# A change to a kernel

A Trainium2 kernel in Tile. Each change is traced through the code before it is run; then its result is given, and at the end why.

## The inputs

From the reference program:

~~~python
D_MODEL = 1024
BATCH = 1
SEQ = 256
DEPTH = 2
N_MIXERS = 2
N_A_LAYERS = (DEPTH + 1) // 2
N_B_LAYERS = DEPTH // 2
N_VRES = max(N_B_LAYERS - 1, 0)
D_FF = 2816
CHUNK = 128
D_SGU = 2 * D_MODEL
SGU_GROUPS = 16
SGU_GROUP_DIM = D_SGU // SGU_GROUPS
RWKV_HEAD = 64
RWKV_HEADS = D_MODEL // RWKV_HEAD
DECAY_LORA = 64
AAA_LORA = 64
MV_LORA = 32
GATE_LORA = 160
GN_EPS = 64e-5
LN_EPS = 1e-5
DN_ALPHA = (2 * DEPTH) ** 0.25
DN_BETA = (8 * DEPTH) ** -0.25
kernel_name = "hybrid_sgu_rwkv7_macaron_deepnorm"
_first_inputs = setup_inputs
_narrow_inputs = setup_inputs
~~~

The reference program's inputs, by name, type and shape:

~~~text
x: float32 [1, 256, 1024]
ln_g: float32 [2, 3, 1024]
ln_b: float32 [2, 3, 1024]
ffn_w_in: float32 [2, 2, 1024, 5632]
ffn_w_out: float32 [2, 2, 2816, 1024]
sgu_w_in: float32 [1, 1024, 4096]
sgu_b_in: float32 [1, 4096]
sgu_ln_g: float32 [1, 2048]
sgu_ln_b: float32 [1, 2048]
sgu_w_sp: float32 [1, 16, 128, 128]
sgu_b_sp: float32 [1, 16, 128]
sgu_w_out: float32 [1, 2048, 1024]
rwkv_mu: float32 [1, 6, 1024]
rwkv_w_rkv: float32 [1, 3, 1024, 1024]
rwkv_w0: float32 [1, 1024]
rwkv_w1: float32 [1, 1024, 64]
rwkv_w2: float32 [1, 64, 1024]
rwkv_a0: float32 [1, 1024]
rwkv_a1: float32 [1, 1024, 64]
rwkv_a2: float32 [1, 64, 1024]
rwkv_v0: float32 [0, 1024]
rwkv_v1: float32 [0, 1024, 32]
rwkv_v2: float32 [0, 32, 1024]
rwkv_g1: float32 [1, 1024, 160]
rwkv_g2: float32 [1, 160, 1024]
rwkv_k_k: float32 [1, 1024]
rwkv_k_a: float32 [1, 1024]
rwkv_r_k: float32 [1, 16, 64]
rwkv_gn_g: float32 [1, 1024]
rwkv_gn_b: float32 [1, 1024]
rwkv_w_o: float32 [1, 1024, 1024]
~~~

## The kernel

This version passes the check below. Parts that the changes do not touch are left out, as marked.

~~~python
import contextlib
import math
import numpy as np
import concourse.bacc as bacc
import concourse.bass as bass
import concourse.tile as tile
from concourse import mybir
from concourse.bass_utils import run_bass_kernel_spmd
F32 = mybir.dt.float32
F32R = mybir.dt.float32r
AF = mybir.ActivationFunctionType
ALU = mybir.AluOpType
AX = mybir.AxisListType
# ... lines 14 to 18 left out
P = 128
# ... lines 20 to 23 left out
ALPHA = 4 ** 0.25
LN_EPS = 1e-5
GN_EPS = 64e-5
KAPPA = math.exp(-0.5)
NH = 16
LOAD_AHEAD = 8
# ... lines 30 to 36 stand in the diff
    same = (i[:, None] // 64) == (i[None, :] // 64)
    tri = (same & (i[:, None] <= i[None, :])).astype(np.float32)
    trix = (same & (i[:, None] < i[None, :])).astype(np.float32)
    s, t = (i % 64)[:, None], np.arange(64)[None, :]
    mask = np.concatenate([(s < t), (s <= t)], 1).astype(np.float32)
    cone = ((i[:, None] // 64) == np.arange(2)[None, :]).astype(np.float32)
    return {
        "c_ident": np.eye(P, dtype=np.float32),
        "c_tri": tri, "c_trix": trix, "c_mask": mask, "c_cone": cone,
        "c_eye32": np.eye(32, dtype=np.float32).reshape(1, 1024),
    }
class Stream:
# ... lines 49 to 55 stand in the diff
        self.units.append(parts)
        return len(self.units) - 1
    def free(self, now, v):
        shut = min((i for i in self.shut if i > now), default=1 << 30)
        n = N_W + (N_WX if self.ext and self.last[v] < shut else 0)
        for d in range(n):
            t = (self.turn + d) % n
            u = self.ring[t]
# ... lines 64 to 72 stand in the diff
            self.loaded.append(t)
    def advance(self, now, ahead, upto=None):
# ... lines 75 to 99 stand in the diff
    def __init__(self, tc, aps, pools):
        self.tc, self.nc, self.a = tc, tc.nc, aps
        self.__dict__.update(pools)
# ... lines 103 to 108 stand in the diff
        self.n = 0
        self.first = {}
    def extra(self, kind):
        if self.ext:
            self.ext.close()
        self.ext = contextlib.ExitStack()
        pool = self.ext.enter_context(self.tc.tile_pool(name="ext" + kind, bufs=1, reuse_waits="tile"))
        self.ws.ext = pool if kind == "w" else None
        self.xpool = pool if kind == "s" else None
    def op(self, fn, *keys):
        self.ops.append((fn, keys, self.ahead))
    def flush(self):
        if self.late:
            self.op(self.late)
        self.late = None
    def after(self, inst, other):
        self.tc.add_manual_dep(inst.ins, other.ins.name, NOSYNC, reason="slot")
    def w(self, key):
        return self.ws.get(self.uid[key])
    def run(self):
        for i, (_, keys, _) in enumerate(self.ops):
# ... lines 130 to 137 stand in the diff
    def s4(self, name, dt=F32, x=False):
        self.n += 1
        if x:
            return self.xpool.tile([P, 1024], dt, tag="s4x", name=f"{name}_{self.n}", bufs=2 * N_WX)
        return self.sp.tile([P, 1024], dt, tag="s4", name=f"{name}_{self.n}")
    def small(self, name, shape, dt=F32, bufs=2):
        return self.sm.tile(shape, dt, tag=name, name=name, bufs=1 if name in ONCE or name[-1] in "01" else bufs)
    def bank(self, pool, tag, name):
        return pool.tile([P, 512], F32, tag=tag, name=name)
    def mmb(self):
        return self.bank(self.mmp, "mm", "mm")
    def tpb(self):
        return self.bank(self.tp, "tp", "tp")
    def accb(self):
        return self.bank(self.accp, "acc", "acc")
    def mm3(self, out, lh, ll, rh, rl, start, stop):
        mm = self.nc.tensor.matmul
        i = mm(out, lhsT=lh, rhs=rh, start=start, stop=False)
        mm(out, lhsT=lh, rhs=rl, start=False, stop=False)
        mm(out, lhsT=ll, rhs=rh, start=False, stop=stop)
        return i
    def split(self, h, l, src):
        self.nc.scalar.copy(h, src)
        self.nc.vector.tensor_tensor(l, src, h.bitcast(F32), op=ALU.subtract)
# ... lines 162 to 181 left out
    def rsqrt(self, v, w):
        rs = self.small("rs", [P, w])
        self.nc.gpsimd.tensor_tensor(rs, v, self.mhalf[:, :w], op=ALU.pow)
        return rs
# ... lines 186 to 195 left out
        nc.vector.scalar_tensor_tensor(out, y, rs, b, op0=ALU.mult, op1=ALU.add)
    def layer_norm(self, acc, x, c, gb):
        nc = self.nc
        y = self.s4("y")
        st = self.small("st", [P, 2, 6])
        for n in range(2):
            s = slice(n * 512, n * 512 + 512)
            nc.vector.scalar_tensor_tensor(y[:, s], acc[n], c, x[:, s], op0=ALU.mult, op1=ALU.add)
            nc.vector.bn_stats(st[:, n, :], y[:, s])
        mv, rs = self.moments(st, LN_EPS / (ALPHA * ALPHA))
        xn = self.s4("x")
        for n in range(2):
            s = slice(n * 512, n * 512 + 512)
            self.affine(y[:, s], mv, rs, gb[0][:, s], gb[1][:, s], xn[:, s])
        return xn
    def proj(self, ps, m, xs, key, us):
        for u in us:
            h, l = self.w((key, u))
            for k in range(2):
# ... lines 215 to 221 stand in the diff
        w = 512 // len(cols)
        for u in range(4):
            parts = []
            for i, c in enumerate(cols):
                parts.append((
                    lambda t, i=i, w=w: t.rearrange("p (k g f) -> p k g f", k=2, f=w)[:, :, i, :],
                    v[:, 2 * u:2 * u + 2, c:c + w]))
            self.defs[key, u] = parts
    def keys(self, key):
        return [(key, u) for u in range(4)]
    def def_rows(self, key, src):
        self.defs[key] = [(lambda t: t, src)]
    def proj_both(self, key, xs, done, between=None):
        st = {}
        def go(m, us):
            def f():
                if m not in st:
                    st[m] = self.mmb()
                self.proj(st[m], m, xs()[m], key, us)
                if us[-1] == 3:
                    done(m, st[m])
            return f
        for i, (us, m) in enumerate((([0, 1], 0), ([0, 1], 1), ([2, 3], 0), ([2, 3], 1))):
            for fn in (between or {}).get(i, ()):
                self.op(fn)
            self.op(go(m, us), *[(key, u) for u in us])
    def proj_seq(self, key, m, xs, done, between=None):
        st = {}
        def go(us):
            def f():
                if not st:
                    st[0] = self.mmb()
                self.proj(st[0], m, xs()[m], key, us)
                if us[-1] == 3:
                    done(m, st[0])
            return f
        for i in range(2):
# ... lines 259 to 265 stand in the diff
        for c in range(NB):
            self.def_cols((tag, "i", c), win, [c * 256, DFF + c * 256])
            for k in range(2):
                r = (2 * c + k) * P
                self.def_rows((tag, "o", c, k), wout[r:r + P, :])
        st = {"xs": [None, None], "h": {}, "hT": {}, "n": [0, 0]}
        def cm(m):
            def f():
                st["xs"][m] = self.to_cm(S["x"][m])
            return f
        def start():
            st["acc"] = [[self.accb() for n in range(2)] for m in range(2)]
        def done(c):
            def f(m, ps):
                if c not in st["h"]:
                    st["h"][c] = self.s4("h")
                hb = st["h"][c]
                o = m * 512
                nc.scalar.activation(hb[:, o + 256:o + 512], ps[:, 0:256], AF.Silu)
                nc.vector.tensor_tensor(hb[:, o:o + 256], hb[:, o + 256:o + 512], ps[:, 256:512], op=ALU.mult)
            return f
# ... lines 287 to 298 left out
        def O(c, m):
            def f():
                t = st["hT"][c]
                n0 = st["n"][m]
                us = [self.w((tag, "o", c, k)) for k in range(2)]
                for n in range(2):
                    s = slice(n * 512, n * 512 + 512)
                    for k in range(2):
                        wh, wl = us[k]
# ... lines 308 to 312 left out
        def ln(m):
            def f():
                S["x"][m] = self.layer_norm(st["acc"][m], S["x"][m], 0.5 / ALPHA, st["gb"])
            return f
        def gb():
            st["gb"] = self.load_gb(i, 2 * j)
        xs = lambda: st["xs"]
        if not self.late:
            self.ahead = 0
        self.op(start)
        self.op(cm(0))
        self.ahead = AHEAD
        self.flush()
        self.proj_seq((tag, "i", 0), 0, xs, done(0))
        self.proj_seq((tag, "i", 1), 0, xs, done(1), {1: [cm(1)]})
        self.proj_seq((tag, "i", 0), 1, xs, done(0))
        self.proj_seq((tag, "i", 1), 1, xs, done(1))
        self.op(T(0))
# ... lines 331 to 336 stand in the diff
            self.op(T(c - 1))
            if c >= 2 and c < NB - 1:
                O(c - 2, 0)
                O(c - 2, 1)
        L = NB - 1
        O(L - 2, 0)
        self.op(T(L))
        O(L - 1, 0)
        O(L, 0)
        self.ahead = AHEAD
        self.op(ln(0))
        O(L - 2, 1)
        O(L - 1, 1)
        O(L, 1)
        self.late = ln(1)
    def sgu(self, S):
# ... lines 353 to 361 left out
        st = {"xs": [None, None], "p": {}, "pT": {}, "u": {}, "n": [0, 0], "bc": {}}
        def cm(m):
            def f():
                st["xs"][m] = self.to_cm(S["x"][m])
            return f
        def start():
            st["v"] = [[self.s4("vz") for h in range(2)] for m in range(2)]
            st["bv"] = [self.bcast(bin_[DSGU + h * D:DSGU + (h + 1) * D], "bv") for h in range(2)]
            st["vst"] = [self.small(f"vst{m}", [P, 4, 6]) for m in range(2)]
# ... lines 371 to 387 left out
        def vdone(p):
            def f(m, ps):
                h, s = p // 2, slice((p % 2) * 512, (p % 2) * 512 + 512)
                v = st["v"][m][h][:, s]
                nc.vector.tensor_tensor(v, ps, st["bv"][h][:, s], op=ALU.add)
                nc.scalar.activation(v, v, AF.Gelu)
                nc.vector.bn_stats(st["vst"][m][:, p, :], v)
            return f
        def vln(m, h):
            def f():
                if h == 0:
                    st["vmom", m] = self.moments(st["vst"][m], LN_EPS)
                mv, rs = st["vmom", m]
                v = st["v"][m][h]
                self.affine(v, mv, rs, st["g"][h], st["b"][h], v)
            return f
        def wspT(h):
            def f():
                def evac(q, ps):
                    nc.scalar.copy(st["wT"][h][:, q * 512:q * 512 + 512], ps)
                self.transpose8(st["wsp"][h], evac)
# ... lines 409 to 425 left out
        def M(p):
# ... lines 427 to 442 left out
            def f():
                for m in range(2):
                    ps = self.tpb()
                    for i in range(4):
                        nc.tensor.transpose(ps[:, i * P:i * P + P], st["u"][p, m][:, i * P:i * P + P], self.ident)
                    t = self.s4("pT", F32R)
                    self.split(t[:, 0:512], t[:, 512:1024], ps)
                    st["pT"][p, m] = t
            return f
        def O(p, i, m):
            def f():
                t = st["pT"][p, m]
                n0 = st["n"][m]
                wh, wl = self.w(("so", 4 * p + i))
# ... lines 457 to 462 left out
        def ln(m):
            def f():
                S["x"][m] = self.layer_norm(st["acc"][m], S["x"][m], 1.0 / ALPHA, st["gb"])
            return f
        def gb():
            st["gb"] = self.load_gb(0, 1)
        xs = lambda: st["xs"]
# ... lines 470 to 480 left out
        self.ahead = 99
        self.proj_both(("sv", 3), xs, vdone(3), {1: [bspT]})
        self.ahead = AHEAD
# ... lines 484 to 497 left out
        self.ahead = 99
# ... lines 499 to 507 left out
        self.ahead = AHEAD
# ... lines 509 to 511 left out
        for i in range(4):
            O(3, i, 1)
        self.late = ln(1)
    def rwkv(self, S):
        nc = self.nc
        a = {k[5:]: v for k, v in self.a.items() if k.startswith("rwkv_")}
        V, G, A = nc.vector, nc.gpsimd, nc.scalar
        mm = nc.tensor.matmul
        for n in range(3):
            for h in range(2):
                self.def_cols(("rw", n, h), a["w_rkv"][0, n], [h * 512])
        for k in range(8):
            self.def_rows(("rwo", k), a["w_o"][0, k * P:(k + 1) * P, :])
# ... lines 525 to 537 stand in the diff
            V.tensor_copy(muT, ps[:, :48])
            wm = self.s4("w1a1m")
            wm4 = wm.rearrange("p (k i e) -> p k i e", k=8, i=2)
            for k in range(8):
                for i in range(2):
# ... lines 543 to 553 stand in the diff
                t = self.s4("g1")
                nc.sync.dma_start(t[:, :640].rearrange("p (k e) -> p k e", k=4),
                                  a["g1"][0, q * 512:q * 512 + 512, :].rearrange("(k p) e -> p k e", p=P))
                st["g1"].append(t)
        def lora_g2():
            t = self.s4("g2")
            nc.sync.dma_start(t, a["g2"][0, 0:P, :])
            t2 = self.s4("g2b")
            nc.sync.dma_start(t2[:32, :], a["g2"][0, P:160, :])
            st["g2"] = (t, t2)
        def params(*names):
            def f():
                for n in names:
                    src = a[n][0].rearrange("h j -> (h j)") if n == "r_k" else a[n][0]
                    st[n] = self.bcast(src, n)
            return f
        def cm(m):
            def f():
# ... lines 572 to 574 left out
                x3 = xf.rearrange("p (k t) -> p k t", k=8)
# ... lines 576 to 585 left out
        def mix(n, m, out, after=None):
            for k in range(8):
                s = slice(k * P, k * P + P)
                i = V.scalar_tensor_tensor(out[:, s], st["xx"][m][:, s], st["mu"][:, n * 8 + k:n * 8 + k + 1],
                                           st["xf"][m][:, s], op0=ALU.mult, op1=ALU.add)
                if k == 0 and after is not None:
                    self.after(i, after)
        def mix_hl(n, m, after=None):
# ... lines 594 to 602 left out
        def lora1(m):
# ... lines 604 to 616 left out
        def lora2_w(m):
# ... lines 618 to 626 left out
        def lora2_a(m):
# ... lines 628 to 636 left out
        def decay(m):
# ... lines 638 to 658 left out
        def kdone(h):
            def f(m, ps):
                if h == 0:
                    st["kk"][m], st["kp"][m] = self.s4("kk"), self.s4("kp")
                s = slice(h * 512, h * 512 + 512)
                V.tensor_tensor(st["kk"][m][:, s], ps, st["k_k"][:, s], op=ALU.mult)
                A.copy(st["kp"][m][:, s], ps)
            return f
        heads = lambda t: t.rearrange("p (h j) -> p h j", j=64)
        per_head = lambda t, n=NH: t.unsqueeze(2).broadcast_to([P, n, 64])
        def kprep(m):
            def f():
                kk, kp, at = st["kk"][m], st["kp"][m], st["a"][m]
# ... lines 672 to 679 left out
                V.scalar_tensor_tensor(t, at, -1.0, st["k_a"], op0=ALU.add, op1=ALU.mult)
                V.scalar_tensor_tensor(kp, t, 1.0, kp, op0=ALU.add, op1=ALU.mult)
                V.tensor_tensor(at, at, kk, op=ALU.mult)
            return f
        lo, hi = slice(0, 64), slice(64, 128)
        def zb(m):
            def f():
                kk, bt = st["kk"][m], st["a"][m]
                Ep, Em, Ex = st["E"][m]
                V.scalar_tensor_tensor(kk, kk, -1.0, Ex, op0=ALU.mult, op1=ALU.mult)
                V.tensor_tensor(bt, bt, Em, op=ALU.mult)
                st["Z", m], st["B", m] = kk, bt
            return f
        def kb(m):
# ... lines 694 to 701 stand in the diff
                G.dma_start(k0[hi, :], bn[lo, :])
                if m == 0:
                    k1 = self.s4("KB")
                    st["KB"][1] = k1
                    G.dma_start(k1[hi, :], kn[hi, :])
                    G.dma_start(k1[lo, :], bn[hi, :])
            return f
        def rdone(h):
            def f(m, ps):
                if h == 0:
                    st["R"][m] = (st["E"][m][0], self.small(f"bonus{m}", [P, NH]))
                R, bo = st["R"][m]
                rk = self.s4("rk")[:, 0:512]
                s = slice(h * 512, h * 512 + 512)
                V.tensor_tensor(R[:, s], ps, st["E"][m][0][:, s], op=ALU.mult)
                V.tensor_tensor(rk, ps, st["kp"][m][:, s], op=ALU.mult)
                V.tensor_tensor(rk, rk, st["r_k"][:, s], op=ALU.mult)
                V.tensor_reduce(bo[:, h * 8:h * 8 + 8], heads(rk), axis=AX.X, op=ALU.add)
            return f
# ... lines 721 to 733 stand in the diff
                if z == 0:
                    st["ZR", m] = [self.s4("ZR", x=True) for q in range(2)]
                src = st["R"][m][0] if z else st["Z", m]
                def evac(q, ps):
                    A.copy(st["ZR", m][q].rearrange("p (b c z t) -> p b c z t", b=4, c=2, z=2)[:, :, :, z, :],
# ... lines 739 to 741 left out
        def cm_kb(m, i):
            def f():
                if i == 1:
                    st["KBT", m] = [self.s4("KBT") for q in range(2)]
# ... lines 746 to 752 left out
        def masked(out, ps, mask):
            n = mask.shape[1]
            V.tensor_tensor(out.rearrange("p (h t) -> p h t", t=n), ps.rearrange("p (h t) -> p h t", t=n),
                            mask.unsqueeze(1).broadcast_to([P, 512 // n, n]), op=ALU.mult)
        def ab(m):
            def f():
                t = self.s4("Aab")
                st["Aab", m] = t
                for c in range(2):
                    ps = self.tpb()
                    for pr in range(8):
                        for e in range(2):
                            pp = slice(e * 64, e * 64 + 64)
                            o = (pr % 4) * 256 + c * P
                            ob = o + 64 * (1 - c)
                            mm(ps[pp, pr * 64:pr * 64 + 64], lhsT=st["KBT", m][pr // 4][pp, ob:ob + 64],
                               rhs=st["ZR", m][pr // 4][pp, o:o + 64], start=True, stop=True,
                               tile_position=(e * 64, e * 64))
                    masked(t[:, c * 512:c * 512 + 512], ps, self.mask[:, 0:64])
                t3 = t.rearrange("p (b z) -> p b z", z=64)
                for blk in range(2):
                    for e in range(2):
                        b0 = blk * 64 + e * 32 + m * 16
                        r0 = e * 64 + blk * 32
# ... lines 777 to 828 stand in the diff
                ps = self.tpb()
                for b in range(16):
                    for e in range(2):
                        r0, q0 = e * 64, e * 64 + 32
                        mm(ps[q0:q0 + 32, b * 32:b * 32 + 32], lhsT=st["Aab", m][r0:r0 + 32, b * 64 + 32:b * 64 + 64],
                           rhs=st["G"][r0:r0 + 32, (m * 16 + b) * 32:(m * 16 + b) * 32 + 32], start=True, stop=True,
                           tile_position=(r0, q0))
                for e in range(2):
                    q0 = e * 64 + 32
                    A.copy(Q[q0:q0 + 32, m * 512:m * 512 + 512], ps[q0:q0 + 32, :])
            for m in range(2):
                ps = self.tpb()
# ... lines 841 to 848 left out
                    V.tensor_copy(st["Hf"][m].rearrange("p (b t) -> p b t", t=64)[d0:d0 + 32, :, 32:64],
                                  ps[d0:d0 + 32, :].rearrange("p (b t) -> p b t", t=32))
        par = lambda h: slice((h % 2) * 64, (h % 2) * 64 + 64)
        col = lambda h: slice((h // 2) * 64, (h // 2) * 64 + 64)
        class Chunk:
# ... lines 854 to 864 left out
            def vu(c_, h, rows=slice(None)):
                return st["VU"][c_.ch][rows, h * 64:h * 64 + 64]
            def av(c_):
# ... lines 868 to 871 left out
            def x(c_):
# ... lines 873 to 878 left out
                X = c_.X = self.small("X", [P, 512])
                A.copy(X[:, 0:256], ps[:, 0:256])
                V.tensor_copy(X[:, 256:512], ps[:, 256:512])
            def rs(c_):
# ... lines 883 to 899 left out
            def s(c_):
# ... lines 901 to 904 left out
                S1 = st["S", c_.ch + 1] = self.small("S", [P, 512])
                wc = st["wc"][:, :, c_.ch].unsqueeze(2).broadcast_to([P, 8, 64])
                s3, p3 = S1.rearrange("p (b i) -> p b i", b=8), ps.rearrange("p (b i) -> p b i", b=8)
                if c_.ch:
                    V.tensor_tensor(S1, ps, st["S", c_.ch], op=ALU.add)
                    V.tensor_tensor(s3, s3, wc, op=ALU.mult)
                else:
                    V.tensor_tensor(s3, p3, wc, op=ALU.mult)
            def y(c_):
                for h in range(NH):
                    mm(st["Y"][c_.m][h % 2][c_.vh, col(h)], lhsT=c_.at(h, 1, slice(None)), rhs=c_.vu(h),
# ... lines 916 to 923 stand in the diff
                       start=k == 0, stop=k == 7)
                gs = self.small(f"gs{m}", [P, 160])
                A.activation(gs, ps[:, :160], AF.Sigmoid)
                ps = self.tpb()
                nc.tensor.transpose(ps[:, 0:P], gs[:, 0:P], self.ident)
                nc.tensor.transpose(ps[0:32, P:2 * P], gs[:, P:160], self.ident)
                gT = self.small(f"gT{m}", [P, 2 * P])
                A.copy(gT[:, 0:P], ps[:, 0:P])
# ... lines 932 to 972 stand in the diff
                st["o"][m] = self.to_cm(st["on", m])
                st["acc", m] = [self.accb() for n in range(2)]
            return f
        def O(k, m):
            def f():
                h, l = st["o"][m]
                wh, wl = self.w(("rwo", k))
                for n in range(2):
# ... lines 981 to 987 stand in the diff
            return f
# ... lines 989 to 1089 stand in the diff
        pools = dict(
            cp=pool("cp", 1), sm=pool("sm", 3),
            wraw=pool("wraw", N_RAW), wwh=pool("wwh", N_W), wwl=pool("wwl", N_W), sp=pool("sp", N_S4),
# ... lines 1093 to 1095 left out
        for n in ("ident", "tri", "trix", "mask"):
# ... lines 1097 to 1100 left out
        nc.vector.memset(b.mhalf, -0.5)
        b.cone = pools["cp"].tile([P, 2], F32, name="cone")
        nc.sync.dma_start(b.cone, a["c_cone"])
# ... lines 1104 to 1109 stand in the diff
        S = {"x": []}
        es.enter_context(tc.manual_schedule(engines=ENG))
        for m in range(2):
# ... lines 1113 to 1131 stand in the diff
    arrays = {k: v for k, v in arrays.items() if v.size}
    arrays.update(consts())
    nc = bacc.Bacc("TRN2", target_bir_lowering=False, num_devices=1)
# ... lines 1135 to 1143 left out
~~~

## The check

Each version is built for the chip and then run in the instruction-level simulator with its race detector on. The run must end, and the outputs must be finite and agree with the reference within bounds. A version can fail by a data race, a semaphore race, a deadlock, NaN or inf, wrong values, a read of memory that it has not written, or a refusal by the build. The simulator fills memory that was never written with NaN and refuses most reads of bytes that still belong to an earlier tile. Tile gives a tile its slot at its first write; tiles of one tag take their slots in the order in which the code first writes them, while other ready work may be reordered; a deadlock over slots is found when the kernel is built.

## Change 1, to the kernel above

~~~diff
--- before.py
+++ after.py
@@ -30,7 +30,7 @@
 SPLIT_AHEAD = 5
 NOSYNC = mybir.DependencyInfo(mybir.DependencyClass.NoSync, mybir.DependencyReason.DATA)
 ONCE = {"mu", "muT", "bsp", "bspT", "wc"}
-N_RAW, N_W, N_WX, N_S4 = 4, 5, 5, 22
+N_RAW, N_W, N_WX, N_S4 = 4, 4, 6, 22
 AHEAD = 4
 def consts():
     i = np.arange(P)
@@ -49,7 +49,7 @@
     def __init__(self, tc, raw, wh, wl):
         self.tc, self.nc, self.raw, self.wh, self.wl = tc, tc.nc, raw, wh, wl
         self.units, self.loaded, self.done = [], [], []
-        self.last, self.shut = {}, []
+        self.last, self.shut, self.native = {}, [], set()
         self.ext, self.turn, self.top = None, 0, -1
         self.ring = [None] * (N_W + N_WX)
     def add(self, parts):
@@ -64,9 +64,12 @@
             if u is None or self.last[u] <= now:
                 return t
         return None
-    def load(self, u):
-        while len(self.loaded) <= u:
+    def load(self, now):
+        while len(self.loaded) < len(self.units):
             v = len(self.loaded)
+            o = v - N_RAW
+            if o >= 0 and (len(self.done) <= o or o in self.native and self.last[o] > now):
+                break
             t = self.raw.tile([P, 1024], F32, tag="raw", name=f"raw{v}")
             for view, src in self.units[v]:
                 self.nc.sync.dma_start(view(t), src)
@@ -75,25 +78,27 @@
         nc = self.nc
         self.top = max(self.top, -1 if upto is None else upto)
         n = len(self.units)
-        while len(self.done) < min(n, self.top + 1 + ahead):
+        self.load(now)
+        while len(self.done) < min(n, self.top + 1 + ahead, len(self.loaded)):
             u = len(self.done)
+            raw = self.loaded[u]
+            if u in self.native:
+                self.done.append((raw, None))
+                continue
             t = self.free(now, u)
             if t is None:
-                assert upto is None or upto < u, "no place for a weight unit"
                 break
-            x = t >= N_W
-            hp, lp = (self.ext, self.ext) if x else (self.wh, self.wl)
+            hp, lp = (self.ext, self.ext) if t >= N_W else (self.wh, self.wl)
             self.ring[t] = u
             self.turn = t + 1
-            self.load(u)
             h = hp.tile([P, 1024], F32R, tag=f"wh{t}", name=f"wh{u}", bufs=1)
             l = lp.tile([P, 1024], F32R, tag=f"wl{t}", name=f"wl{u}", bufs=1)
-            raw = self.loaded[u]
             nc.scalar.copy(h, raw)
             nc.vector.tensor_tensor(l, raw, h.bitcast(F32), op=ALU.subtract)
             self.loaded[u] = None
             self.done.append((h, l))
-            self.load(min(n - 1, u + N_RAW))
+            self.load(now)
+        assert upto is None or upto < len(self.done), "no place for a weight unit"
     def get(self, i):
         return self.done[i]
 class Builder:
@@ -103,6 +108,8 @@
         self.ws = Stream(tc, self.wraw, self.wwh, self.wwl)
         self.ext = self.late = None
         self.ahead = AHEAD
+        self.native = set()
+        self.rst = None
         self.ops = []
         self.uid = {}
         self.defs = {}
@@ -130,8 +137,10 @@
             for k in keys:
                 if k not in self.uid:
                     self.uid[k] = self.ws.add(self.defs[k])
+                    if k[0] in self.native:
+                        self.ws.native.add(self.uid[k])
                 self.ws.last[self.uid[k]] = i
-        self.ws.load(N_RAW - 1)
+        self.ws.load(-1)
         for i, (fn, keys, ahead) in enumerate(self.ops):
             self.ws.advance(i - 1, ahead, max((self.uid[k] for k in keys), default=None))
             fn()
@@ -215,7 +224,10 @@
                 kk = 2 * u + k
                 s = slice(k * 512, k * 512 + 512)
                 c = slice(kk * P, kk * P + P)
-                i = self.mm3(ps, xs[0][:, c], xs[1][:, c], h[:, s], l[:, s], kk == 0, kk == 7)
+                if l is None:
+                    i = self.nc.tensor.matmul(ps, lhsT=xs[:, c], rhs=h[:, s], start=kk == 0, stop=kk == 7)
+                else:
+                    i = self.mm3(ps, xs[0][:, c], xs[1][:, c], h[:, s], l[:, s], kk == 0, kk == 7)
                 self.first.setdefault(key, i)
     def def_cols(self, key, src, cols):
         v = src.rearrange("(k p) f -> p k f", p=P)
@@ -259,7 +271,7 @@
             for fn in (between or {}).get(i, ()):
                 self.op(fn)
             self.op(go([2 * i, 2 * i + 1]), (key, 2 * i), (key, 2 * i + 1))
-    def ffn(self, i, j, S):
+    def ffn(self, i, j, S, hooks=()):
         nc = self.nc
         win, wout = self.a["ffn_w_in"][i, j], self.a["ffn_w_out"][i, j]
         tag = f"f{i}{j}"
@@ -331,6 +343,8 @@
         for c in range(2, NB):
             if c == 4:
                 self.op(gb)
+            if c in (6, 8) and hooks:
+                self.op(hooks[c == 8])
             if c >= NB - 2:
                 self.ahead = 99
             self.proj_both((tag, "i", c), xs, done(c))
@@ -525,13 +539,21 @@
         st = {"xs": {}, "E": {}, "kk": [None, None], "kp": [None, None], "a": [None, None],
               "R": [None, None], "KB": [None] * 4, "KBT": {}, "A": {}, "VU": [None] * 4, "vb": [None, None],
               "sg": [None, None], "Y": {}, "o": {}, "xf": [None, None], "xx": [None, None]}
-        def start():
-            mu = self.small("mu", [48, P])
+        def loads():
+            mu = st["mu"] = self.small("mu", [48, P])
             nc.sync.dma_start(mu, a["mu"][0].rearrange("n (k p) -> (n k) p", p=P))
-            w = self.s4("w1a1")
+            w = st["w1a1"] = self.s4("w1a1")
             w4 = w.rearrange("p (k i e) -> p k i e", k=8, i=2)
             for i, n in enumerate(("w1", "a1")):
                 nc.sync.dma_start(w4[:, :, i, :], a[n][0].rearrange("(k p) e -> p k e", p=P))
+            for n, b0 in (("w2", "w0"), ("a2", "a0")):
+                t = self.s4(n)
+                nc.sync.dma_start(t[:64, :], a[n][0])
+                nc.sync.dma_start(t[64:65, :], a[b0])
+                st[n] = t
+        def start():
+            mu, w = st["mu"], st["w1a1"]
+            w4 = w.rearrange("p (k i e) -> p k i e", k=8, i=2)
             ps = self.tpb()
             nc.tensor.transpose(ps[:, :48], mu, self.ident[:48, :48])
             muT = self.small("muT", [P, 48])
@@ -543,11 +565,6 @@
                     c = (3 + i) * 8 + k
                     A.activation(wm4[:, k, i, :], w4[:, k, i, :], AF.Copy, scale=muT[:, c:c + 1])
             st["mu"], st["w1a1"] = muT, (w, wm)
-            for n, b0 in (("w2", "w0"), ("a2", "a0")):
-                t = self.s4(n)
-                nc.sync.dma_start(t[:64, :], a[n][0])
-                nc.sync.dma_start(t[64:65, :], a[b0])
-                st[n] = t
         def lora_g():
             st["g1"] = []
             for q in range(2):
@@ -694,8 +711,7 @@
             def f():
                 kn, bn = st["E"][m][1], st["B", m]
                 st["K", m] = kn
-                i = V.tensor_tensor(kn, st["kp"][m], kn, op=ALU.mult)
-                self.after(i, self.first["rw", 0, 1])
+                V.tensor_tensor(kn, st["kp"][m], kn, op=ALU.mult)
                 k0 = self.s4("KB")
                 st["KB"][2 * m] = k0
                 G.dma_start(k0[lo, :], kn[lo, :])
@@ -721,13 +737,30 @@
         def vdone(h):
             def f(m, ps):
                 if h == 0:
-                    st["VU"][2 * m], st["VU"][2 * m + 1], st["vb"][m] = self.s4("VU"), self.s4("VU"), self.s4("vb")
-                s = slice(h * 512, h * 512 + 512)
-                A.copy(st["VU"][2 * m][0:64, s], ps[0:64, :])
-                A.copy(st["VU"][2 * m + 1][64:128, s], ps[64:128, :])
-                vb = st["vb"][m][:, s]
-                V.tensor_tensor(heads(vb), heads(ps), per_head(st["R"][m][1][:, h * 8:h * 8 + 8], 8), op=ALU.mult)
-                V.tensor_tensor(vb, vb, st["gn_b"][:, s], op=ALU.add)
+                    st["vb"][m] = self.s4("vb", x=True)
+                A.copy(st["vb"][m][:, h * 512:h * 512 + 512], ps)
+            return f
+        def vu(m):
+            def f():
+                for c in range(2):
+                    t = st["VU"][2 * m + c] = self.s4("VU")
+                    r = slice(c * 64, c * 64 + 64)
+                    A.copy(t[r, :], st["vb"][m][r, :])
+            return f
+        def bonus(m):
+            def f():
+                vb = st["vb"][m]
+                V.tensor_tensor(heads(vb), heads(vb), per_head(st["R"][m][1]), op=ALU.mult)
+                V.tensor_tensor(vb, vb, st["gn_b"], op=ALU.add)
+            return f
+        def stash(m):
+            def f():
+                G.dma_start(self.dX[m], S["x"][m])
+            return f
+        def unstash(m):
+            def f():
+                S["x"][m] = self.s4("x")
+                nc.sync.dma_start(S["x"][m], self.dX[m])
             return f
         def cm_zr(m, z):
             def f():
@@ -777,52 +810,63 @@
                         G.dma_start(self.dA[b0:b0 + 16].rearrange("b s t -> s b t"),
                                     t3[r0:r0 + 32, :, blk * 32:blk * 32 + 32])
             return f
-        def scores(m):
-            def f():
-                for c in range(2):
-                    ch = 2 * m + c
+        def scores(m, c, q):
+            def f():
+                ch = 2 * m + c
+                if q == 0:
                     st["A"][ch] = [self.s4("A", x=m == 0) for e in range(2)]
-                    for q in range(2):
-                        ps = [self.tpb() for e in range(2)]
-                        for i in range(4):
-                            for e in range(2):
-                                pp = slice(e * 64, e * 64 + 64)
-                                o = i * 256 + c * P
-                                mm(ps[e][:, i * P:i * P + P], lhsT=st["KBT", m][q][pp, o:o + P],
-                                   rhs=st["ZR", m][q][pp, o:o + P], start=True, stop=True)
-                        for e in range(2):
-                            masked(st["A"][ch][e][:, q * 512:q * 512 + 512], ps[e], self.mask)
-            return f
-        def inverse():
-            Mt, Ht, Tt = self.s4("M"), self.s4("H"), self.small("T1", [P, 256])
-            nc.sync.dma_start(Ht, a_eye.partition_broadcast(P))
-            G.dma_start(Mt, self.dA.rearrange("b s t -> b (s t)"))
-            M3, H3 = (t.rearrange("p (s t) -> p s t", s=32) for t in (Mt, Ht))
-            for s in range(31):
+                ps = [self.tpb() for e in range(2)]
+                for i in range(4):
+                    for e in range(2):
+                        pp = slice(e * 64, e * 64 + 64)
+                        o = i * 256 + c * P
+                        mm(ps[e][:, i * P:i * P + P], lhsT=st["KBT", m][q][pp, o:o + P],
+                           rhs=st["ZR", m][q][pp, o:o + P], start=True, stop=True)
+                for e in range(2):
+                    masked(st["A"][ch][e][:, q * 512:q * 512 + 512], ps[e], self.mask)
+            return f
+        def inv_load():
+            st["M"], st["H"] = self.s4("M"), self.s4("H")
+            nc.sync.dma_start(st["H"], a_eye.partition_broadcast(P))
+            G.dma_start(st["M"], self.dA.rearrange("b s t -> b (s t)"))
+        def inv_step(s):
+            def f():
+                if s == 0:
+                    st["T1"] = self.small("T1", [P, 256])
+                M3, H3 = (st[k].rearrange("p (s t) -> p s t", s=32) for k in "MH")
                 n = 31 - s
-                hv, tv = H3[:, 0:s + 1, s + 1:32], Tt[:, :(s + 1) * n].rearrange("p (s t) -> p s t", t=n)
+                hv, tv = H3[:, 0:s + 1, s + 1:32], st["T1"][:, :(s + 1) * n].rearrange("p (s t) -> p s t", t=n)
                 V.tensor_tensor(tv, H3[:, 0:s + 1, s:s + 1].broadcast_to([P, s + 1, n]),
                                 M3[:, s:s + 1, s + 1:32].broadcast_to([P, s + 1, n]), op=ALU.mult)
                 V.tensor_tensor(hv, hv, tv, op=ALU.add)
-            G.dma_start(self.dH.rearrange("b s t -> b (s t)"), Ht)
+            return f
+        def inv_out():
+            Mt, Ht = st["M"], st["H"]
+            M3, H3 = (t.rearrange("p (s t) -> p s t", s=32) for t in (Mt, Ht))
+            q = nc.sync
+            q.dma_start(self.dH.rearrange("b s t -> b (s t)"), Ht)
             last = V.tensor_copy(M3[0:64], H3[0:64].rearrange("p s t -> p t s"))
-            G.dma_start(self.dG.rearrange("b s t -> b (s t)"), Mt[0:64, :])
             Hf = [self.s4("Hf", x=True) for m in range(2)]
-            Gt = self.s4("G")
-            st["Hf"], st["G"] = Hf, Gt
-            for e in range(2):
-                G.dma_start(Gt.rearrange("p (b t) -> p b t", t=32)[e * 64:e * 64 + 32],
-                            self.dG[e * 32:e * 32 + 32].rearrange("b s t -> s b t"))
             for m in range(2):
                 z = V.memset(Hf[m], 0.0)
                 self.after(z, last)
-                for blk in range(2):
-                    for e in range(2):
-                        b0 = blk * 64 + e * 32 + m * 16
-                        r0 = e * 64 + blk * 32
-                        G.dma_start(
-                            Hf[m].rearrange("p (b t) -> p b t", t=64)[r0:r0 + 32, :, blk * 32:blk * 32 + 32],
-                            self.dH[b0:b0 + 16].rearrange("b s t -> s b t"))
+            q.dma_start(self.dG.rearrange("b s t -> b (s t)"), Mt[0:64, :])
+            Gt = self.s4("G")
+            st["Hf"], st["G"] = Hf, Gt
+            def back(blk, e):
+                for m in range(2):
+                    b0 = blk * 64 + e * 32 + m * 16
+                    r0 = e * 64 + blk * 32
+                    q.dma_start(
+                        Hf[m].rearrange("p (b t) -> p b t", t=64)[r0:r0 + 32, :, blk * 32:blk * 32 + 32],
+                        self.dH[b0:b0 + 16].rearrange("b s t -> s b t"))
+            for e in range(2):
+                back(1, e)
+            for e in range(2):
+                q.dma_start(Gt.rearrange("p (b t) -> p b t", t=32)[e * 64:e * 64 + 32],
+                            self.dG[e * 32:e * 32 + 32].rearrange("b s t -> s b t"))
+            for e in range(2):
+                back(0, e)
         def offdiag():
             Q = self.s4("Q")
             for m in range(2):
@@ -916,8 +960,7 @@
                        start=h < 2 and c_.ch == 0, stop=True, tile_position=(0, c_.c * 64), skip_group_check=True)
         def lora_g1(m):
             def f():
-                t = self.s4("mix")
-                mix(5, m, t)
+                t = st["mg", m]
                 ps = self.tpb()
                 for k in range(8):
                     mm(ps[:, :160], lhsT=t[:, k * P:k * P + P], rhs=st["g1"][k // 4][:, (k % 4) * 160:(k % 4) * 160 + 160],
@@ -932,41 +975,52 @@
                 A.copy(gT[0:32, P:2 * P], ps[0:32, P:2 * P])
                 st["gT", m] = gT
             return f
-        def gate(m):
+        def mixg(m):
+            def f():
+                st["mg", m] = self.s4("mix")
+                mix(5, m, st["mg", m])
+            return f
+        def mixv(m):
+            def f():
+                st["xs"][2, m] = self.s4("mix", x=True)
+                mix(2, m, st["xs"][2, m])
+            return f
+        def gate(m, n):
             def f():
                 gT = st["gT", m]
-                g = st["g", m] = self.s4("g")
-                for n in range(2):
-                    s = slice(n * 512, n * 512 + 512)
-                    ps = self.mmb()
-                    mm(ps, lhsT=gT[:, 0:P], rhs=st["g2"][0][:, s], start=True, stop=False)
-                    mm(ps, lhsT=gT[0:32, P:2 * P], rhs=st["g2"][1][:32, s], start=False, stop=True)
-                    A.copy(g[:, s], ps)
-            return f
-        def out(m):
-            def f():
-                y, o = self.s4("yc"), self.s4("o")
-                pe = lambda t, e: t.rearrange("p (b e j) -> p b e j", b=8, e=2)[:, :, e, :]
-                for e in range(2):
-                    Y = heads(st["Y"][m][e])
-                    yn, q = pe(y, e), pe(o, e)
-                    s1 = self.small("sa", [P, 8])
-                    V.tensor_reduce(s1, Y, axis=AX.X, op=ALU.add)
-                    V.tensor_scalar(s1, s1, 1.0 / 64, None, op0=ALU.mult)
-                    V.tensor_tensor(yn, Y, per_head(s1, 8), op=ALU.subtract)
-                    A.activation(q, yn, AF.Square)
-                    s2 = self.small("sb", [P, 8])
-                    V.tensor_reduce(s2, q, axis=AX.X, op=ALU.add)
-                    V.tensor_scalar(s2, s2, 1.0 / 64, GN_EPS, op0=ALU.mult, op1=ALU.add)
-                    rs = self.rsqrt(s2, 8)
-                    V.tensor_tensor(yn, yn, per_head(rs, 8), op=ALU.mult)
-                for n in range(2):
-                    s = slice(n * 512, n * 512 + 512)
-                    yn = y[:, s]
-                    V.tensor_tensor(yn, yn, st["gn_g"][:, s], op=ALU.mult)
-                    V.tensor_tensor(yn, yn, st["vb"][m][:, s], op=ALU.add)
-                    V.tensor_tensor(o[:, s], yn, st["g", m][:, s], op=ALU.mult)
-                st["on", m] = o
+                if n == 0:
+                    st["g", m] = self.s4("g")
+                s = slice(n * 512, n * 512 + 512)
+                ps = self.tpb()
+                mm(ps, lhsT=gT[:, 0:P], rhs=st["g2"][0][:, s], start=True, stop=False)
+                mm(ps, lhsT=gT[0:32, P:2 * P], rhs=st["g2"][1][:32, s], start=False, stop=True)
+                A.copy(st["g", m][:, s], ps)
+            return f
+        def outn(m, e):
+            def f():
+                if e == 0:
+                    st["yc", m], st["on", m] = self.s4("yc"), self.s4("o")
+                pe = lambda t: t.rearrange("p (b e j) -> p b e j", b=8, e=2)[:, :, e, :]
+                Y = heads(st["Y"][m][e])
+                yn, q = pe(st["yc", m]), pe(st["on", m])
+                s1 = self.small("sa", [P, 8])
+                V.tensor_reduce(s1, Y, axis=AX.X, op=ALU.add)
+                V.tensor_scalar(s1, s1, 1.0 / 64, None, op0=ALU.mult)
+                V.tensor_tensor(yn, Y, per_head(s1, 8), op=ALU.subtract)
+                A.activation(q, yn, AF.Square)
+                s2 = self.small("sb", [P, 8])
+                V.tensor_reduce(s2, q, axis=AX.X, op=ALU.add)
+                V.tensor_scalar(s2, s2, 1.0 / 64, GN_EPS, op0=ALU.mult, op1=ALU.add)
+                rs = self.rsqrt(s2, 8)
+                V.tensor_tensor(yn, yn, per_head(rs, 8), op=ALU.mult)
+            return f
+        def outg(m, n):
+            def f():
+                s = slice(n * 512, n * 512 + 512)
+                yn = st["yc", m][:, s]
+                V.tensor_tensor(yn, yn, st["gn_g"][:, s], op=ALU.mult)
+                V.tensor_tensor(yn, yn, st["vb"][m][:, s], op=ALU.add)
+                V.tensor_tensor(st["on", m][:, s], yn, st["g", m][:, s], op=ALU.mult)
             return f
         def out_cm(m):
             def f():
@@ -981,7 +1035,7 @@
                     s = slice(n * 512, n * 512 + 512)
                     self.mm3(st["acc", m][n], h[:, k * P:k * P + P], l[:, k * P:k * P + P], wh[:, s], wl[:, s],
                              k == 0, k == 7)
-            self.op(f, ("rwo", k))
+            return f
         def ln(m):
             def f():
                 S["x"][m] = self.layer_norm(st["acc", m], S["x"][m], 1.0 / ALPHA, st["gb"])
@@ -989,101 +1043,67 @@
         def gb():
             st["gb"] = self.load_gb(1, 1)
         a_eye = self.a["c_eye32"][0]
-        xs = lambda n: (lambda: (st["xs"][n, 0], st["xs"].get((n, 1))))
-        op = self.op
         C = [Chunk(ch) for ch in range(4)]
-        self.ws.shut.append(len(self.ops))
-        op(lambda: self.extra("s"))
-        op(start)
-        op(params("k_k"))
-        op(cm(0))
-        op(mix_hl(1, 0))
-        self.flush()
-        op(lora1(0))
-        self.proj_seq(("rw", 1, 0), 0, xs(1), kdone(0))
-        op(cm(1))
-        op(params("k_a"))
-        op(lora2_w(0))
-        op(lora2_a(0))
-        op(mix_hl(1, 1))
-        op(decay(0))
-        self.proj_seq(("rw", 1, 0), 1, xs(1), kdone(0))
-        op(lora1(1))
-        self.proj_both(("rw", 1, 1), xs(1), kdone(1))
-        op(kprep(0))
-        op(lora2_w(1))
-        op(lora2_a(1))
-        op(decay(1))
-        op(mix_hl(0, 0))
-        op(mix_hl(0, 1))
-        op(zb(0))
-        op(kprep(1))
-        op(params("r_k"))
-        op(lora_g)
-        self.proj_both(("rw", 0, 0), xs(0), rdone(0))
-        op(zb(1))
-        op(cm_kb(0, 1))
-        op(cm_zr(0, 0))
-        op(ab(0))
-        op(lora_g1(0))
-        op(lora_g1(1))
-        op(cm_kb(1, 1))
-        op(cm_zr(1, 0))
-        op(ab(1))
-        self.proj_both(("rw", 0, 1), xs(0), rdone(1))
-        op(mix_hl(2, 0, ("rw", 0, 1)))
-        op(mix_hl(2, 1, ("rw", 0, 1)))
-        op(kb(0))
-        op(kb(1))
-        op(cm_kb(0, 0))
-        op(cm_kb(1, 0))
-        op(params("gn_b"))
-        self.proj_both(("rw", 2, 0), xs(2), vdone(0))
-        self.proj_both(("rw", 2, 1), xs(2), vdone(1))
-        op(inverse)
+        self.native |= NATIVE
+        ops, keys, acc = {}, {}, {}
+        def proj_part(n, h, m, i):
+            key = ("rw", n, h)
+            us = [2 * i, 2 * i + 1]
+            done = (rdone, kdone, vdone)[n](h)
+            def f():
+                if (key, m) not in acc:
+                    acc[key, m] = self.mmb()
+                self.proj(acc[key, m], m, st["xs"][n, m], key, us)
+                if i == 1:
+                    done(m, acc[key, m])
+            return f
+        for n, c in enumerate("RKV"):
+            for h in range(2):
+                for m in range(2):
+                    for i in range(2):
+                        t = f"{c}{h}{m}{i}"
+                        ops[t] = proj_part(n, h, m, i)
+                        keys[t] = [(("rw", n, h), 2 * i), (("rw", n, h), 2 * i + 1)]
         for m in range(2):
-            op(cm_zr(m, 1))
-            op(scores(m))
-        op(lora_g2)
-        op(offdiag)
-        op(C[0].av)
-        op(C[0].x)
-        op(gate(0))
-        op(C[0].rs)
-        op(C[0].u)
-        op(C[1].av)
-        op(C[0].s)
-        op(C[0].y)
-        op(C[1].x)
-        op(C[1].rs)
-        op(C[1].u)
-        op(C[2].av)
-        op(C[1].s)
-        op(C[1].y)
-        op(params("gn_g"))
-        op(C[2].x)
-        op(C[2].rs)
-        op(C[2].u)
-        op(C[3].av)
-        op(C[2].s)
-        op(C[2].y)
-        op(C[3].x)
-        op(gate(1))
-        op(C[3].rs)
-        op(C[3].u)
-        op(C[3].y)
-        op(lambda: self.extra("w"))
-        op(out(0))
-        op(out_cm(0))
-        op(gb)
-        for k in range(8):
-            O(k, 0)
-        op(out(1))
-        op(out_cm(1))
-        op(ln(0))
-        for k in range(8):
-            O(k, 1)
-        self.late = ln(1)
+            ops.update({
+                f"cm{m}": cm(m), f"mixK{m}": mix_hl(1, m), f"mixR{m}": mix_hl(0, m), f"mixV{m}": mixv(m),
+                f"vu{m}": vu(m), f"bo{m}": bonus(m), f"st{m}": stash(m), f"un{m}": unstash(m),
+                f"mixG{m}": mixg(m), f"l1_{m}": lora1(m), f"lw{m}": lora2_w(m), f"la{m}": lora2_a(m),
+                f"dec{m}": decay(m), f"kp{m}": kprep(m), f"zb{m}": zb(m), f"kb{m}": kb(m),
+                f"cB{m}": cm_kb(m, 1), f"cK{m}": cm_kb(m, 0), f"cZ{m}": cm_zr(m, 0), f"cR{m}": cm_zr(m, 1),
+                f"ab{m}": ab(m), f"g1_{m}": lora_g1(m), f"oc{m}": out_cm(m), f"ln{m}": ln(m),
+            })
+            for i in range(2):
+                ops[f"ga{m}{i}"] = gate(m, i)
+                ops[f"on{m}{i}"] = outn(m, i)
+                ops[f"og{m}{i}"] = outg(m, i)
+                for q in range(2):
+                    ops[f"sc{m}{i}{q}"] = scores(m, i, q)
+            for k in range(8):
+                ops[f"O{k}{m}"] = O(k, m)
+                keys[f"O{k}{m}"] = [("rwo", k)]
+        for c in C:
+            for n in ("av", "x", "rs", "u", "s", "y"):
+                ops[f"{n}{c.ch}"] = getattr(c, n)
+        for i in range(31):
+            ops[f"i{i}"] = inv_step(i)
+        for n in ("k_k", "k_a", "r_k", "gn_b", "gn_g"):
+            ops["p:" + n] = params(n)
+        ops.update({"iload": inv_load, "iout": inv_out, "od": offdiag, "g1": lora_g, "g2": lora_g2, "gb": gb,
+                    "xw": lambda: self.extra("w"), "ahead": None})
+        def emit(started):
+            if not started:
+                self.op(loads)
+                self.op(start)
+            self.ws.shut.append(len(self.ops))
+            self.op(lambda: self.extra("s"))
+            for t in ORDER.split():
+                if t == "flush":
+                    self.flush()
+                else:
+                    self.op(ops[t], *keys.get(t, ()))
+            self.late = ops["ln1"]
+        return (loads, start), emit
 def body(tc, nc, stages, **a):
     with contextlib.ExitStack() as es:
         pool = lambda name, bufs, **k: es.enter_context(tc.tile_pool(name=name, bufs=bufs, **k))
@@ -1104,6 +1124,7 @@
         dp = pool("dp", 1, space=DRAM)
         b.dA = dp.tile([P, 32, 32], F32, name="dA")
         b.dH = dp.tile([P, 32, 32], F32, name="dH")
+        b.dX = dp.tile([2, P, 1024], F32, name="dX")
         b.dG = dp.tile([64, 32, 32], F32, name="dG")
         x = a["x"].rearrange("b (m p) d -> (b m) p d", p=P)
         o = a["out"].rearrange("b (m p) d -> (b m) p d", p=P)
@@ -1113,19 +1134,31 @@
             t = b.s4("x")
             S["x"].append(t)
             nc.sync.dma_start(t, x[m])
-        for s in stages:
+        if "rwkv" in stages:
+            hooks, emit = b.rwkv(S)
+        for s, t in zip(stages, stages[1:] + type(stages)([None])):
             if s[0] == "f":
-                b.ffn(int(s[1]), int(s[2]), S)
+                b.ffn(int(s[1]), int(s[2]), S, hooks if t == "rwkv" else ())
             elif s == "sgu":
                 b.sgu(S)
             else:
-                b.rwkv(S)
+                emit(s != stages[0])
         b.flush()
         b.extra("w")
         b.run()
         b.ext.close()
         for m in range(2):
             nc.sync.dma_start(o[m], S["x"][m])
+ORDER = """
+p:k_k cm0 st0 mixK0 flush l1_0 K000 K001 cm1 st1 p:k_a lw0 la0 mixK1 dec0 K010 K011 l1_1
+K100 K101 lw1 la1 dec1 mixV0 K110 K111 mixV1 kp0 V000 V001 zb0 V010 V011 cB0 cZ0 kp1 V100 V101 ab0 zb1 V110 V111 g1 mixG0 cB1 cZ1 ab1
+mixR0 g1_0 mixG1 iload mixR1 g1_1 p:r_k R000 R001 i0 i1 kb0 cK0 R010 i2 i3 i4 R011 i5 i6 i7 kb1 cK1 R100 i8 i9 i10
+R101 i11 i12 i13 cR0 R110 i14 i15 i16 sc000 i17 i18 R111 i19 i20 i21 sc001 i22 i23 sc010 i24 i25 sc011 i26 i27 g2 i28 i29 i30 iout
+cR1 sc100 sc101 p:gn_b vu0 vu1 ga00 ga01 od bo0 bo1 av0 x0 rs0 sc110 u0 av1 sc111 s0 y0 ga10 x1 rs1 ga11 u1 av2 s1 y1 p:gn_g
+x2 rs2 on00 u2 on01 av3 og00 og01 s2 y2 x3 rs3 u3 y3
+xw on10 oc0 gb on11 O00 O10 O20 og10 O30 O40 og11 O50 O60 O70 oc1 un0 un1 ln0 O01 O11 O21 O31 O41 O51 O61 O71
+"""
+NATIVE = {("rw", 2, 0), ("rw", 2, 1)}
 STAGES = ("f00", "sgu", "f01", "f10", "rwkv", "f11")
 def kernel(**inputs):
     arrays = {k: np.asarray(v) for k, v in inputs.items()}
~~~

### Trace

1. Hunks in order.
 - `N_W, N_WX` go 5, 5 to 4, 6.
 - `Stream`: `native` set; `load(now)` gates raw slots; `advance` hands native units over as `(raw, None)`.
 - `Builder`: `native`, `rst`; `run` marks native units and calls `load(-1)`.
 - `proj`: one matmul when `l is None`.
 - `ffn`: `hooks` at c 6 and 8.
 - `rwkv`: `start` split into `loads` and `start`; `kb` loses a NoSync edge; `vdone` copies into an `x=True` tile; new `vu`, `bonus`, `stash`, `unstash`; `scores`, `inverse`, `gate`, `out` cut up; `mixv` is `x=True`; `O` returns f.
 - The op list becomes `ORDER`; DRAM tile `dX`; the stage loop passes hooks.

2. Weight space. `wwh`/`wwl` tags go from 5 to 4 each (8 KiB less per partition). The ext pool goes from 10 to 12 tiles of 4 KiB (8 KiB more). Net 0, and the ring stays at 10 entries.

3. Raw ring. Unit order in rwkv is K0, K1, V0, V1, R0, R1, four units each. Does V1 unit 0 load while V0 unit 0 is still wanted? `o in self.native and self.last[o] > now` breaks until V010 has been emitted. At V100 `now` is past V010, so units 0 and 1 load; V101 comes after V011, so units 2 and 3 load. R0 loads after V1's last uses. The assert `upto < len(self.done)` holds on these trips.

4. Native operands. `st["xs"][2, m]` is an F32 tile, `h` is the raw F32 tile, and `xs[:, c]` is 128 columns. Both sit in SBUF, the output is a full `mmb` bank, and `start=kk == 0` opens each group. Legal.

5. Native lookup. `k[0]` for `(("rw",2,0),u)` is `("rw",2,0)`, in `NATIVE`; for `("rwo",k)` it is a string, not in it. `self.native |= NATIVE` runs before `run()`.

6. Hooks. NB = 2816/256 = 11, so c = 6 and c = 8 both occur, and `hooks[c == 8]` picks loads, then start. `st["mu"]` and `st["w1a1"]` are written by `loads` before `start` reads them.

7. Stash. `st0` follows `cm0`; `st1` follows `flush`, hence f10's `ln(1)`. `un0` and `un1` precede `ln0`. Both sides name `self.dX[m]`, a Tile DRAM tile, so the read is tracked against the write. Closed.

8. Chunk inputs. `vu0 vu1` read `vb` before `bo0 bo1` overwrite it in place. `sc100 sc101` fill A for chunk 2 before `av2`, and `sc110 sc111` fill chunk 3 before `av3`. The inverse steps 0 to 30 all precede `iout`, which precedes `od`.

9. s4 slots near the tight spot. After ab1: xf/xx 4, kp 2, B 2, E 4, KBT 4, Aab 2, g1 2, mixG0 1, about 21 of 22. `g1_0`'s matmuls run on TensorE and can free mixG0, and finishing mixR0's mix frees xf0 and xx0. `mix_hl`, `decay` and `lora2_*` are left out, so this total cannot be made exact; no overrun is shown.

10. s4x slots, 2 * 6 = 12. Printed first writes ahead of Hf, `mix_hl`'s left out: mixV0, mixV1, vb0, vb1, ZR0 two, ZR1 two, A for chunks 0 and 1 four: 12. The last reads of mixV0 and mixV1 are V0/V1 projections, so these two no longer hold slots when Hf's two are written. The printed count fits while the pool is open.

11. How long is the pool open? `extra` does `self.ext.close()` and opens a new "ext" pool. `xw` calls `self.extra("w")`. After `xw` the order reads `on10 oc0 gb on11 O00 O10 O20 og10 O30 O40 og11`. Which tiles do these read? `outg(1, n)` runs `V.tensor_tensor(yn, yn, st["vb"][m][:, s], op=ALU.add)`, and `vb` now comes from `self.s4("vb", x=True)`, hence from `self.xpool`, the pool just closed. In the version before, `vb` was `self.s4("vb")` in the permanent pool, so closing was harmless. `vb0` is safe: og00 and og01 stand before `xw`. `vb1` is not.

12. Does anything claim vb1's bytes before og11? The ext "w" pool covers the same 48 KiB if it is opened at the same place. R's four units free the four native slots after R111, so rwo 0 to 3 can sit there until their `O*1` ops. At O00, `top+1+ahead` reaches rwo4, which takes a ring slot at or past 4, i.e. `wh4`/`wl4` in ext. O10 places rwo5, O20 rwo6, O30 rwo7, and O40 can place f11's first unit. That is 8 to 10 of the 12 positions of 4 KiB, all emitted before og11. If vb1 lies at `wl5`'s place, that is written at O10 by `nc.vector.tensor_tensor(l, raw, ...)`.

13. What follows? A tile's release depends on all its accessors, and vb1's accessors include og10 and og11. With `reuse_waits="tile"`, the write of `wl5` waits on that release. That write stands on VectorE ahead of og10 and og11, and the kernel runs under `manual_schedule(engines=ENG)`; ENG's contents are left out. VectorE's queue is strict FIFO by the Trainium skill's tensor-engine page. So `wl5` waits for og11, and og11 stands behind `wl5`: a cycle.

14. Other outcomes of the same fault: if the release were fixed at the close, og10 would read weight bytes, or be refused as a read of a dead tile. How Tile treats an access after a pool's close is not stated, so the form is less sure than the fault.

15. PSUM. `out_cm(0)` takes two `acc` banks after on00/on01 read Y of m = 0; `oc1` comes after on11. `gate` moves to `tpb`. These close on their order.

16. Forecast. The leading fault is `vb` of half 1 read after `xw` closed its pool, with ext weight tiles written over that space first in VectorE order. The likeliest form is a slot wait that never ends, found at build; a read of another tile's bytes is second.

Verdict before the run: it deadlocks (chance of passing: 16 in 100).

### Result

The version passed the check.

## Why change 1 passed

A near version deadlocked:

~~~text
DeadlockException: Deadlock detected!
Tile Aab_190_6362 (needed by I-6380, InstTensorTensor from kernel.py::771) is waiting for a slot of tag 's4' of pool 'sp' (bufs=22); all of that tag's slots are held by Aab_176_6219, Em_158_5944, Em_165_6089, Ep_157_5943, Ep_164_6088, KBT_172_6189, KBT_173_6190, KBT_186_6332, KBT_187_6333, a_153_5921, a_163_6081, g1_180_6276, g1_181_6278, kp_148_5892, kp_161_6009, r_k_179_6274, x_138_5717, x_146_5832, xf_140_5788, xf_149_5895, xx_141_5789, xx_150_5896.
If the tiles on a line above must be live at the same time, raise bufs= for their tag or give some of them another tag.
  line 1154, in kernel: with tile.TileContext(nc) as tc:
~~~

From that version to this one (the hunks that bear on the fault; one other is left out):

~~~diff
--- before.py
+++ after.py
@@ -31,5 +31,5 @@
 NOSYNC = mybir.DependencyInfo(mybir.DependencyClass.NoSync, mybir.DependencyReason.DATA)
 ONCE = {"mu", "muT", "bsp", "bspT", "wc"}
-N_RAW, N_W, N_WX, N_S4 = 4, 5, 5, 22
+N_RAW, N_W, N_WX, N_S4 = 4, 4, 6, 22
 AHEAD = 4
 def consts():
@@ -738,11 +738,28 @@
             def f(m, ps):
                 if h == 0:
-                    st["VU"][2 * m], st["VU"][2 * m + 1], st["vb"][m] = self.s4("VU"), self.s4("VU"), self.s4("vb")
-                s = slice(h * 512, h * 512 + 512)
-                A.copy(st["VU"][2 * m][0:64, s], ps[0:64, :])
-                A.copy(st["VU"][2 * m + 1][64:128, s], ps[64:128, :])
-                vb = st["vb"][m][:, s]
-                V.tensor_tensor(heads(vb), heads(ps), per_head(st["R"][m][1][:, h * 8:h * 8 + 8], 8), op=ALU.mult)
-                V.tensor_tensor(vb, vb, st["gn_b"][:, s], op=ALU.add)
+                    st["vb"][m] = self.s4("vb", x=True)
+                A.copy(st["vb"][m][:, h * 512:h * 512 + 512], ps)
+            return f
+        def vu(m):
+            def f():
+                for c in range(2):
+                    t = st["VU"][2 * m + c] = self.s4("VU")
+                    r = slice(c * 64, c * 64 + 64)
+                    A.copy(t[r, :], st["vb"][m][r, :])
+            return f
+        def bonus(m):
+            def f():
+                vb = st["vb"][m]
+                V.tensor_tensor(heads(vb), heads(vb), per_head(st["R"][m][1]), op=ALU.mult)
+                V.tensor_tensor(vb, vb, st["gn_b"], op=ALU.add)
+            return f
+        def stash(m):
+            def f():
+                G.dma_start(self.dX[m], S["x"][m])
+            return f
+        def unstash(m):
+            def f():
+                S["x"][m] = self.s4("x")
+                nc.sync.dma_start(S["x"][m], self.dX[m])
             return f
         def cm_zr(m, z):
@@ -1051,4 +1068,5 @@
             ops.update({
                 f"cm{m}": cm(m), f"mixK{m}": mix_hl(1, m), f"mixR{m}": mix_hl(0, m), f"mixV{m}": mixv(m),
+                f"vu{m}": vu(m), f"bo{m}": bonus(m), f"st{m}": stash(m), f"un{m}": unstash(m),
                 f"mixG{m}": mixg(m), f"l1_{m}": lora1(m), f"lw{m}": lora2_w(m), f"la{m}": lora2_a(m),
                 f"dec{m}": decay(m), f"kp{m}": kprep(m), f"zb{m}": zb(m), f"kb{m}": kb(m),
@@ -1107,4 +1125,5 @@
         b.dA = dp.tile([P, 32, 32], F32, name="dA")
         b.dH = dp.tile([P, 32, 32], F32, name="dH")
+        b.dX = dp.tile([2, P, 1024], F32, name="dX")
         b.dG = dp.tile([64, 32, 32], F32, name="dG")
         x = a["x"].rearrange("b (m p) d -> (b m) p d", p=P)
@@ -1132,11 +1151,11 @@
             nc.sync.dma_start(o[m], S["x"][m])
 ORDER = """
-p:k_k cm0 mixK0 flush l1_0 K000 K001 cm1 p:k_a lw0 la0 mixK1 dec0 K010 K011 l1_1
-K100 K101 lw1 la1 dec1 K110 K111 kp0 zb0 mixR0 cB0 cZ0 ab0 kp1 zb1 p:r_k g1 mixR1 R000 R001 cB1 cZ1 ab1 iload
-R010 R011 mixG0 mixG1 kb0 kb1 p:gn_b R100 i0 i1 R101 i2 i3 g1_0 i4 i5 R110 i6 i7 R111 i8 i9 mixV0 mixV1 g1_1 i10 i11 i12
-cK0 cR0 V000 i13 i14 V001 i15 i16 V010 i17 i18 V011 i19 i20 cK1 cR1 V100 i21 i22 sc000 V101 i23 i24 sc001 V110 i25 i26 sc010 V111 i27 i28
-sc011 i29 i30 g2 iout sc100 sc101 ga00 ga01 od av0 x0 rs0 sc110 u0 av1 sc111 s0 y0 ga10 x1 rs1 ga11 u1 av2 s1 y1 p:gn_g
+p:k_k cm0 st0 mixK0 flush l1_0 K000 K001 cm1 st1 p:k_a lw0 la0 mixK1 dec0 K010 K011 l1_1
+K100 K101 lw1 la1 dec1 mixV0 K110 K111 mixV1 kp0 V000 V001 zb0 V010 V011 cB0 cZ0 kp1 V100 V101 ab0 zb1 V110 V111 g1 mixG0 cB1 cZ1 ab1
+mixR0 g1_0 mixG1 iload mixR1 g1_1 p:r_k R000 R001 i0 i1 kb0 cK0 R010 i2 i3 i4 R011 i5 i6 i7 kb1 cK1 R100 i8 i9 i10
+R101 i11 i12 i13 cR0 R110 i14 i15 i16 sc000 i17 i18 R111 i19 i20 i21 sc001 i22 i23 sc010 i24 i25 sc011 i26 i27 g2 i28 i29 i30 iout
+cR1 sc100 sc101 p:gn_b vu0 vu1 ga00 ga01 od bo0 bo1 av0 x0 rs0 sc110 u0 av1 sc111 s0 y0 ga10 x1 rs1 ga11 u1 av2 s1 y1 p:gn_g
 x2 rs2 on00 u2 on01 av3 og00 og01 s2 y2 x3 rs3 u3 y3
-xw on10 oc0 gb on11 O00 O10 O20 og10 O30 O40 og11 O50 O60 O70 oc1 ln0 O01 O11 O21 O31 O41 O51 O61 O71
+xw on10 oc0 gb on11 O00 O10 O20 og10 O30 O40 og11 O50 O60 O70 oc1 un0 un1 ln0 O01 O11 O21 O31 O41 O51 O61 O71
 """
 NATIVE = {("rw", 2, 0), ("rw", 2, 1)}
~~~

The tightest printed place is tag `s4`, 22 slots, at the second `Aab` tile. In the near version all 22 holders are named. They include `x_138_5717`, `x_146_5832` and `r_k_179_6274`, while `Aab_190_6362` waits. There `S["x"][m]` stays live until `ln`, and `p:r_k` precedes `ab1`.

Here `st0` and `st1` run `G.dma_start(self.dX[m], S["x"][m])`. That is the last access of the old tiles, because `un0 un1` bind fresh ones before `ln0`. `p:r_k` now follows `ab1`. Taking three from the 22 holders and adding `mixG0` gives 20, so the second `Aab` makes 21.

The message names the holders and the waiter; the rule behind it is that a tile's release depends on all its accessors, so a slot frees only after its holder's last accessor.

The values survive because `unstash` reads the same Tile DRAM tile `dX` that `stash` wrote, and Tile tracks that dependency. The V inputs and `vb` use `x=True`. The 14 tiles of `s4x` whose allocation is printed, `mix_hl`'s left out, are never more than 12 at once, because `V111` ends the use of both `mixV` tiles before `Hf` is written.

`vb` of half 1 is read after `xw`, yet no data cycle exists. `og11` needs no weight unit, and units `rwo` 4 to 7 serve only matmuls. Which order the engines took is not shown.

On a chip. No chip run of this version is shown, and a pass in the simulator leaves that open.

The trace in hindsight. Step 13 went wrong: "`wl5` waits for og11, and og11 stands behind `wl5`: a cycle." It took the order in which the code emits VectorE work for its queue order, although it noted that `ENG` was left out. Strict FIFO governs instructions once queued; it does not say that Tile queues them in code order. The stated check allows other ready work to be reordered, and the printed `outg` reads only `yc`, `gn_g`, `vb` and `g`, none of which needs `wl5`. The place of `vb1` under `wl5` in step 12 was also assumed; no printed line gives addresses across the two pools.

Step 3 was late by some ops: V1 units 0 and 1 may load from `V011`, when `now` is already `V010`, and units 2 and 3 from `cB0`, when `now` is already `V011`. Step 12 calls the four permanent ring places "native", a word the code keeps for unsplit units. Steps 7 and 9 held: the near message supports 21 of 22. The suspected second outcome, a dead-tile read, did not occur.

To carry over. When a tile is read after its pool is closed, establish a cycle from dependencies, from the order in which a tag's tiles take their slots, or from a queue order that is known to be fixed (as by `manual_schedule` with that engine listed) before forecasting deadlock; the order in which the code emits the work is not enough. When a change parks a long-lived tile in DRAM, recount the tag's holders at its fullest point.
